# A change to a kernel

A Trainium2 kernel in Tile for eight cores. Each change is traced through the code before it is run; then its result is given, and at the end why.

## The inputs

From the reference program:

~~~python
D_MODEL = 2048
BATCH = 1
SEQ = 256
DEPTH = 2
N_A_LAYERS = max(1, DEPTH // 2)
N_B_LAYERS = DEPTH - N_A_LAYERS
D_SGU = D_MODEL
SGU_CHUNK = 128
SGU_GROUPS = 16
SGU_GROUP_DIM = D_SGU // SGU_GROUPS
HEAD_DIM = 128
N_HEADS = D_MODEL // HEAD_DIM
MOBA_BLOCK = 256
MOBA_TOPK = 3
Q_CHUNK = 8
D_FF = -(-8 * D_MODEL // (3 * 256)) * 256
EPS = 1e-6
kernel_name = "yoco_sgu_moba_hybrid"
_drawn_inputs = setup_float32
def setup_float32(seed: int = 0) -> dict:
    key = jax.random.key(0)
    ks = iter(jax.random.split(key, 32))
    f32 = jnp.float32
    nrm = lambda shape, scale: jax.random.normal(next(ks), shape, f32) * scale
    gain = lambda shape: 1.0 + 0.02 * jax.random.normal(next(ks), shape, f32)
    return {
        "x": jax.random.normal(next(ks), (BATCH, SEQ, D_MODEL), f32),
        "a_norm": gain((N_A_LAYERS, D_MODEL)),
        "a_w_in": nrm((N_A_LAYERS, D_MODEL, 2 * D_SGU), D_MODEL ** -0.5),
        "a_ln_g": gain((N_A_LAYERS, D_SGU)),
        "a_ln_b": nrm((N_A_LAYERS, D_SGU), 0.02),
        "a_w_s": nrm((N_A_LAYERS, SGU_GROUPS, SGU_CHUNK, SGU_CHUNK), SGU_CHUNK ** -0.5),
        "a_b_s": gain((N_A_LAYERS, SGU_GROUPS, SGU_CHUNK)),
        "a_w_out": nrm((N_A_LAYERS, D_SGU, D_MODEL), D_SGU ** -0.5),
        "kv_norm": gain((D_MODEL,)),
        "w_k": nrm((D_MODEL, D_MODEL), D_MODEL ** -0.5),
        "w_v": nrm((D_MODEL, D_MODEL), D_MODEL ** -0.5),
        "k_norm": gain((HEAD_DIM,)),
        "b_norm": gain((N_B_LAYERS, D_MODEL)),
        "b_w_q": nrm((N_B_LAYERS, D_MODEL, D_MODEL), D_MODEL ** -0.5),
        "b_q_norm": gain((N_B_LAYERS, HEAD_DIM)),
        "b_w_o": nrm((N_B_LAYERS, D_MODEL, D_MODEL), D_MODEL ** -0.5),
        "ffn_norm": gain((DEPTH, D_MODEL)),
        "ffn_w_gate": nrm((DEPTH, D_MODEL, D_FF), D_MODEL ** -0.5),
        "ffn_w_up": nrm((DEPTH, D_MODEL, D_FF), D_MODEL ** -0.5),
        "ffn_w_down": nrm((DEPTH, D_FF, D_MODEL), D_FF ** -0.5),
    }
def setup_float32(seed=0):
    import zlib
    import numpy as np
    out = dict(_drawn_inputs(seed))
    spreads = {}
    factors = {'a_norm': 3.049,
     'a_ln_g': 7.11,
     'a_ln_b': 6.998,
     'a_b_s': 4.636,
     'kv_norm': 8.0,
     'k_norm': 8.0,
     'b_norm': 8.0,
     'b_q_norm': 8.0,
     'ffn_norm': 3.37}
    for name, (base, spread) in spreads.items():
        noise = np.random.default_rng([zlib.crc32(name.encode()), seed]).standard_normal(out[name].shape)
        drawn = base * np.exp(spread * noise) if base else spread * noise
        out[name] = __import__('jax').numpy.asarray(drawn.astype(out[name].dtype))
    for name, factor in factors.items():
        out[name] = (out[name] * factor).astype(out[name].dtype)
    return out
def setup_inputs():
    return {k: jnp.asarray(v).astype(jnp.bfloat16) for k, v in setup_float32(0).items()}
~~~

## The kernel

This version passes the check below.

~~~python
from concourse import mybir, bass, masks
CORES = ("core_a", "core_b", "hbm")
EPS = 1e-6
def input_shard_spec():
    return {
        "a_ln_g": (None, CORES),
        "a_ln_b": (None, CORES),
        "a_w_s": (None, CORES, None, None),
        "a_b_s": (None, CORES, None),
        "a_w_out": (None, None, CORES),
        "w_k": (None, CORES),
        "w_v": (None, CORES),
        "b_w_q": (None, None, CORES),
        "b_w_o": (None, None, CORES),
        "ffn_norm": (None, CORES),
        "ffn_w_gate": (None, None, CORES),
        "ffn_w_up": (None, None, CORES),
    }
def kernel(tc, ins, outs):
    nc = tc.nc
    BF, F32, HF = mybir.dt.bfloat16, mybir.dt.float32, mybir.dt.float16
    A = mybir.ActivationFunctionType
    O = mybir.AluOpType
    X = mybir.AxisListType.X
    ET = mybir.EngineType
    CH = (0, 1)
    RSQ = 2048 ** -0.5
    import contextlib
    with contextlib.ExitStack() as es:
        wp = es.enter_context(tc.sbuf_pool(name="wp", bufs=1))
        sp = es.enter_context(tc.sbuf_pool(name="sp", bufs=2))
        mm = es.enter_context(tc.psum_pool(name="mm", bufs=4))
        tr = es.enter_context(tc.psum_pool(name="tr", bufs=2))
        st = es.enter_context(tc.psum_pool(name="st", bufs=2))
        es.enter_context(tc.manual_schedule(engines={ET.PE, ET.Activation, ET.DVE, ET.Pool, ET.SP}))
        win_t = wp.tile([128, 8192], BF, name="win")
        win = win_t[:].rearrange("p (k c) -> p k c", c=512)
        wout = wp.tile([128, 16, 256], BF, name="wout")
        gu = wp.tile([128, 16, 1408], BF, name="gu")
        dn = wp.tile([128, 12288], BF, name="dn")
        qh = wp.tile([128, 12288], BF, name="qh")
        wo = wout
        qkv = qh[:].rearrange("p (k c) -> p k c", c=768)
        x_t = wp.tile([128, 6144], BF, name="x_t")
        xn0 = wp.tile([128, 2048], BF, name="xn0")
        aa_t = wp.tile([128, 4096], BF, name="aa_t")
        hg = [x_t[:, 0:6144].rearrange("p (r i s) -> p r i s", r=8, i=6), qh[:, 0:6144].rearrange("p (r i s) -> p r i s", r=8, i=6)]
        dn0 = dn[:].rearrange("p (i c) -> p i c", c=2048)
        dn1 = dn[:].rearrange("p (r i c) -> p r i c", r=8, i=6)
        ag1 = [wp.tile([128, 8, 2, 128], BF, name=f"ag1_{c}") for c in CH]
        ag2 = [wp.tile([128, 8, 2, 128], BF, name=f"ag2_{c}") for c in CH]
        ag3 = [wp.tile([128, 8, 2, 128], BF, name=f"ag3_{c}") for c in CH]
        aa = [aa_t[:, c * 2048:(c + 1) * 2048].rearrange("p (j r f) -> p j r f", j=2, r=8) for c in CH]
        part_ = [win_t[:, 4096 + c * 2048:4096 + (c + 1) * 2048].rearrange("p (j r f) -> p j r f", j=2, r=8) for c in CH]
        wf = win_t[:, 0:4096].bitcast(F32)
        su_, gl_ = [wf[:, q * 768:(q + 1) * 768].rearrange("p (i s) -> p i s", i=6) for q in range(2)]
        pe_ = wf[:, 1536:2048].rearrange("p (h k) -> p h k", h=2)
        ga = [t[:].rearrange("p r i f -> p r (i f)") for t in ag3]
        bnr = [wp.tile([128, 8, 6], F32, name=f"bnr{c}") for c in CH]
        srow = [[wp.tile([8, 128], F32, name=f"srow{k}_{c}") for c in CH] for k in range(3)]
        ident = wp.tile([128, 128], BF, name="ident")
        idf = wp.tile([128, 128], F32, name="idf")
        ones = wp.tile([128, 128], BF, name="ones")
        onesf = wp.tile([128, 128], F32, name="onesf")
        tri = wp.tile([128, 128], F32, name="tri")
        cmask = wp.tile([128, 128], BF, name="cmask")
        masks.make_identity(nc, ident[:])
        warm = gu[:, 15, 0:512]
        nc.vector.memset(warm, 1.0)
        for _ in range(14):
            wps = st.tile([128, 512], F32, name="wps", tag="st")
            nc.tensor.matmul(wps[:], lhsT=warm[:, 0:128], rhs=warm, start=True, stop=True)
        nc.vector.memset(onesf[:], 1.0)
        nc.vector.memset(ones[:], 1.0)
        shared = [qh, x_t, *ag1, *ag2, *ag3, aa_t, *bnr, *srow[0], *srow[1], *srow[2]]
        NS = 40
        cc = es.enter_context(tc.collective(replica_groups=[list(range(8))], shared_outs=[t[:] for t in shared], sems=NS))
        sems = list(cc.sems)
        def bcast(dst, src, tens, pat="R p i s -> S p R i s", kind="repeat"):
            sem = sems.pop(0)
            inc = cc.remote_dma_broadcast_einops(dst, src, remote_sem=sem, **{kind: pat})
            cc.wait_inc(sem, inc, acquire=[dst])
        masks.make_identity(nc, idf[:])
        mh = wp.tile([128, 4], F32, name="mh")
        nc.vector.memset(mh[:], -0.5)
        def rsqrt(o, i, n=1):
            nc.gpsimd.tensor_tensor(o, i, mh[:, 0:n], O.pow)
        def bcast_row(r):
            d = sp.tile([128, 128], F32, name="dg", tag="w5", bufs=3)
            nc.vector.tensor_scalar(d[:], idf[:], r, None, O.mult)
            rp = st.tile([128, 512], F32, name="rp", tag="st")
            nc.tensor.matmul(rp[:, 0:128], lhsT=onesf[:], rhs=d[:], start=True, stop=True)
            return rp
        masks.make_causal_mask(nc, cmask[:], -1e30)
        nc.gpsimd.memset(tri[:], 1.0)
        nc.gpsimd.affine_select(out=tri[:], in_=tri[:], compare_op=O.is_ge, fill=0.0, base=0, pattern=[[1, 128]], channel_multiplier=-1)
        x = ins["x"][0]
        nc.scalar.preload_act_table(A.Gelu_apprx_tanh)
        xn = [xn0[:], x_t[:, 0:2048]]
        for h in range(2):
            nc.sync.dma_start(out=xn[0][:, h * 1024:(h + 1) * 1024], in_=x[0:128, h * 1024:(h + 1) * 1024])
        pid = nc.sync.partition_id()
        G = wp.tile([54, 128], BF, name="G")
        rowv = lambda a: a.rearrange("(r f) -> r f", f=128)
        nc.scalar.dma_start(out=G[0:16, :], in_=rowv(ins["a_norm"][0]))
        ws = wp.tile([128, 2, 128], BF, name="ws")
        lng = wp.tile([128, 256], BF, name="lng")
        lnb = wp.tile([128, 256], BF, name="lnb")
        bsr = wp.tile([1, 256], BF, name="bsr")
        def late_loads(part):
            if part == 0:
                nc.gpsimd.dma_start(out=ws[:], in_=ins["a_w_s"][0].rearrange("g t s -> t g s"))
                nc.gpsimd.dma_start(out=G[48:52, :], in_=ins["ffn_norm"].rearrange("l (r f) -> (l r) f", f=128))
                nc.gpsimd.dma_start(out=bsr[:], in_=ins["a_b_s"][0].flatten().unsqueeze(0))
                return
            nc.gpsimd.dma_start(out=lng[:], in_=ins["a_ln_g"][0].partition_broadcast(128))
            nc.gpsimd.dma_start(out=lnb[:], in_=ins["a_ln_b"][0].partition_broadcast(128))
            nc.gpsimd.dma_start(out=G[16:32, :], in_=rowv(ins["b_norm"][0]))
            nc.gpsimd.dma_start(out=G[32:48, :], in_=rowv(ins["kv_norm"]))
            nc.gpsimd.dma_start(out=G[52:53, :], in_=rowv(ins["k_norm"]))
            nc.gpsimd.dma_start(out=G[53:54, :], in_=rowv(ins["b_q_norm"][0]))
        kview = lambda a: a.rearrange("(k p) c -> p k c", p=128)
        xown = [wp.tile([128, 256], BF, name=f"xown{c}") for c in CH]
        def load_k(dst, src, step):
            for k in range(0, 16, step):
                nc.sync.dma_start(out=dst[:, k:k + step, :], in_=src[:, k:k + step, :])
        wi = kview(ins["a_w_in"][0])
        for k in range(0, 16, 4):
            if k == 12:
                nc.sync.dma_start(out=xn[1], in_=x[128:256, :])
            for h in range(2):
                nc.sync.dma_start(out=win[:, k:k + 4, h * 256:(h + 1) * 256],
                                  in_=wi[:, k:k + 4, bass.ds(pid * 256 + h * 2048, 256)])
        for c in CH:
            nc.sync.dma_start(out=xown[c][:], in_=x[c * 128:(c + 1) * 128, bass.ds(pid * 256, 256)])
        load_k(wout, kview(ins["a_w_out"][0]), 4)
        def load_gu(l):
            g, u = kview(ins["ffn_w_gate"][l]), kview(ins["ffn_w_up"][l])
            for (lo, hi), (ul, uh) in (((0, 256), (0, 320)), ((256, 704), (320, 704))):
                st_ = 4 if hi == 256 else 2
                for k in range(0, 16, st_):
                    nc.sync.dma_start(out=gu[:, k:k + st_, lo:hi], in_=g[:, k:k + st_, lo:hi])
                    nc.sync.dma_start(out=gu[:, k:k + st_, 704 + ul:704 + uh], in_=u[:, k:k + st_, ul:uh])
        load_gu(0)
        for i in range(5):
            nc.sync.dma_start(out=dn0[:, i, :], in_=ins["ffn_w_down"][0][bass.ds(pid * 704 + i * 128, 128), :])
        nc.sync.dma_start(out=dn0[0:64, 5, :], in_=ins["ffn_w_down"][0][bass.ds(pid * 704 + 640, 64), :])
        for j, w in enumerate((ins["b_w_q"][0], ins["w_k"], ins["w_v"])):
            wv = kview(w)
            for k in range(0, 16, 4):
                nc.sync.dma_start(out=qkv[:, k:k + 4, j * 256:(j + 1) * 256], in_=wv[:, k:k + 4, :])
        gT = wp.tile([128, 54], F32, name="gT")
        an, bn, kvn, fn, kg, qg = gT[:, 0:16], gT[:, 16:32], gT[:, 32:48], gT[:, 48:52], gT[:, 52:53], gT[:, 53:54]
        def gains(lo, hi):
            p = tr.tile([128, 1024], BF, name="gtp", tag="tr")
            nc.tensor.transpose(p[:, 0:hi], G[0:hi, :], ident[0:hi, 0:hi])
            nc.vector.tensor_copy(gT[:, lo:hi], p[:, lo:hi])
        xT, rsn, rsb, cmp_ = [None, None], [None, None], [None, None], [None, None]
        rr_ = [None, None]
        def stage0_ss(c):
            ss = sp.tile([128, 2], F32, name="ss")
            junk = ag3[c][:].rearrange("p r i s -> p (r i s)")
            nc.scalar.activation(junk[:, 0:1024], xn[c][:, 0:1024], A.Square, scale=RSQ, accum_out=ss[:, 0:1])
            nc.vector.scalar_tensor_tensor(junk[:, 1024:2048], xn[c][:, 1024:2048], 1.0 / 2048, xn[c][:, 1024:2048], O.mult, O.mult, accum_out=ss[:, 1:2])
            m = sp.tile([128, 1], F32, name="rm")
            nc.vector.scalar_tensor_tensor(m[:], ss[:, 0:1], EPS, ss[:, 1:2], O.add, O.add)
            r = sp.tile([128, 1], F32, name="rr")
            rsqrt(r[:], m[:])
            rr_[c] = r
        def stage0(c):
            r = rr_[c]
            if c == 0:
                gains(0, 16)
            db = sp.tile([128, 128], BF, name="db")
            nc.vector.tensor_scalar(db[:], ident[:], r[:], None, O.mult)
            xT[c] = x_t[:, 2048 + c * 2048:2048 + (c + 1) * 2048].bitcast(HF).rearrange("p (k s) -> p k s", k=16)
            for h in range(4):
                p = tr.tile([128, 4, 128], F32, name="xtp", tag="tr")
                for k in range(4):
                    nc.tensor.matmul(p[:, k, :], lhsT=xn[c][:, (h * 4 + k) * 128:(h * 4 + k + 1) * 128], rhs=db[:], start=True, stop=True)
                if h % 2 == 0:
                    nc.vector.tensor_tensor(xT[c][:, h * 4:h * 4 + 4, :], p[:],
                                            an[:, h * 4:h * 4 + 4].unsqueeze(2).to_broadcast([128, 4, 128]), O.mult)
                else:
                    for k in range(4):
                        nc.scalar.activation(xT[c][:, h * 4 + k, :], p[:, k, :], A.Copy, scale=an[:, h * 4 + k:h * 4 + k + 1])
            rb = sp.tile([128, 1], BF, name="rb")
            nc.vector.tensor_copy(rb[:], r[:])
            rf = sp.tile([128, 1], F32, name="rf")
            nc.vector.tensor_copy(rf[:], rb[:])
            nc.vector.reciprocal(rf[:], rf[:])
            rsn[c] = wp.tile([128, 1], F32, name=f"rsn{c}")
            nc.vector.tensor_tensor(rsn[c][:], rf[:], r[:], O.mult)
        def stage0b(c):
            rp = bcast_row(rsn[c][:])
            rsb[c] = wp.tile([128, 128], F32, name=f"rsb{c}")
            nc.vector.tensor_copy(rsb[c][:], rp[:, 0:128])
        uT, vv, xo = [None] * 2, [None] * 2, [None] * 2
        def stage1(c):
            up = mm.tile([128, 512], F32, name="up", tag="mm")
            vp = mm.tile([128, 512], F32, name="vp", tag="mm")
            for k in range(16):
                f = dict(start=k == 0, stop=k == 15)
                for m in range(2):
                    nc.tensor.matmul(up[:, m * 128:(m + 1) * 128], lhsT=win[:, k, m * 128:(m + 1) * 128], rhs=xT[c][:, k, :],
                                     start=k == 0 and m == 0, stop=k == 15 and m == 1)
                nc.tensor.matmul(vp[:, 0:256], lhsT=xT[c][:, k, :], rhs=win[:, k, 256:512], **f)
                if k == 4:
                    stage0b(c)
                if k == 10 and c == 0:
                    stage0_ss(1)
                if k % 4 == 3 and k < 15:
                    yield "pe", 1.05
            vv[c] = sp.tile([128, 256], F32, name=f"vv{c}", tag="vv")
            nc.scalar.activation(vv[c][:], vp[:, 0:256], A.Gelu_apprx_tanh, scale=rsn[c][:])
            bs = sp.tile([128, 6], F32, name="bs")
            nc.vector.bn_stats(bs[:], vv[c][:])
            bcast(bnr[c][:], bs[:], bnr[c], "R p f -> S p R f")
            ut = sp.tile([128, 256], F32, name="ut", tag="w1", bufs=2)
            nc.vector.tensor_tensor(ut[:].rearrange("p (m s) -> p m s", m=2), up[:, 0:256].rearrange("p (m s) -> p m s", m=2),
                                    rsb[c][:].unsqueeze(1).to_broadcast([128, 2, 128]), O.mult)
            uT[c] = sp.tile([128, 256], F32, name=f"uT{c}", tag="uT")
            nc.scalar.activation(uT[c][:], ut[:], A.Gelu_apprx_tanh)
            yield "pe", 1.05
            yield "lat", 3.7
            yield from stage_mix(c)
        xg = [None] * 2
        def make_xg(c, r, gain):
            xg[c] = sp.tile([128, 2, 128], F32, name=f"xg{c}", tag=f"xg{c}", bufs=1)
            for m in range(2):
                nc.vector.tensor_scalar(xg[c][:, m, :], r[:, m, :], gain[:, m:m + 1], None, O.mult)
        def own_x(c):
            p = tr.tile([128, 2, 128], BF, name="xop", tag="tr")
            for m in range(2):
                nc.tensor.transpose(p[:, m, :], xown[c][:, m * 128:(m + 1) * 128], ident[:])
            xo[c] = sp.tile([128, 2, 128], F32, name=f"xo{c}", tag=f"xr{c}")
            nc.vector.tensor_copy(xo[c][:], p[:])
            make_xg(c, xo[c], fn[:, 0:2])
        wT = wp.tile([128, 2, 128], BF, name="wT")
        def setup_ws():
            p = tr.tile([128, 2, 128], BF, name="wsp", tag="tr")
            for g in range(2):
                nc.tensor.transpose(p[:, g, :], ws[:, g, :], ident[:])
            nc.vector.tensor_tensor(wT[:], p[:], tri[:].unsqueeze(1).to_broadcast([128, 2, 128]), O.mult)
        def stage_mix(c):
            mp = mm.tile([128, 512], F32, name="mp", tag="mm")
            for g in range(2):
                nc.tensor.matmul(mp[:, g * 128:(g + 1) * 128], lhsT=ones[0:1, :], rhs=bsr[:, g * 128:(g + 1) * 128], start=g == 0, stop=False)
            ag = sp.tile([128, 2], F32, name="ag")
            nc.vector.bn_aggr(ag[:], bnr[c][:])
            rs = sp.tile([128, 1], F32, name="rs")
            nc.vector.tensor_scalar(ag[:, 1:2], ag[:, 1:2], EPS, None, O.add)
            rsqrt(rs[:], ag[:, 1:2])
            t = sp.tile([128, 256], F32, name="nt", tag="w1", bufs=2)
            nc.vector.scalar_tensor_tensor(t[:], vv[c][:], ag[:, 0:1], lng[:], O.subtract, O.mult)
            n = sp.tile([128, 256], HF, name="nn", tag="w3", bufs=3)
            nc.vector.scalar_tensor_tensor(n[:], t[:], rs[:], lnb[:], O.mult, O.add)
            yield "lat", 1.3
            for g in range(2):
                nc.tensor.matmul(mp[:, g * 128:(g + 1) * 128], lhsT=n[:, g * 128:(g + 1) * 128], rhs=wT[:, g, :], start=False, stop=g == 1)
            y = sp.tile([128, 2, 128], BF, name="y", tag="snd", bufs=4)
            nc.vector.tensor_tensor(y[:].rearrange("p g t -> p (g t)"), mp[:, 0:256], uT[c][:], O.mult)
            bcast(ag1[c][:], y[:], ag1[c])
            yield "pe", 0.2
        mb, rn = [None] * 2, [None] * 2
        def stats(c, r, srow_c, nat=False):
            yield "lat", 0.8
            sq = sp.tile([128, 2, 128], BF, name="sq", tag="w3", bufs=3)
            nc.scalar.activation(sq[:], r[:], A.Square, scale=RSQ)
            p = st.tile([128, 512], F32, name="sqp", tag="st")
            for m in range(2):
                nc.tensor.matmul(p[0:1, 0:128], lhsT=ones[:, 0:1], rhs=sq[:, m, :], start=m == 0, stop=m == 1)
            rr = sp.tile([1, 128], F32, name="srs")
            nc.vector.tensor_copy(rr[:], p[0:1, 0:128])
            bcast(srow_c[:], rr[:], srow_c, "R p f -> S (R p) f")
            yield "lat", 4.5
            p = st.tile([128, 512], F32, name="rsp", tag="st")
            nc.tensor.matmul(p[:, 0:1], lhsT=srow_c[:], rhs=onesf[0:8, 0:1], start=True, stop=True)
            m = sp.tile([128, 1], F32, name="rm")
            nc.vector.tensor_scalar(m[:], p[:, 0:1], EPS, None, O.add)
            rn[c] = sp.tile([128, 1], F32, name="rn")
            rsqrt(rn[c][:], m[:])
            if nat:
                mb[c] = sp.tile([128, 2], F32, name="mb")
                nc.vector.tensor_scalar(mb[c][:, 0:1], m[:], EPS, None, O.mult)
                nc.vector.tensor_tensor(mb[c][:, 1:2], m[:], rn[c][:], O.mult)
            yield "lat", 1.2
            rp = bcast_row(rn[c][:])
            rsb[c] = sp.tile([128, 128], F32, name="rsb_")
            nc.vector.tensor_copy(rsb[c][:], rp[:, 0:128])
            yield "pe", 0.3
            yield "set", ("rsb", c)
        xr = [None] * 2
        def stage_out(c, w, src, dst, gain, srow_c, name, res):
            p = mm.tile([128, 512], F32, name="op", tag="mm")
            s = sp.tile([128, 2, 128], BF, name="sx", tag="snd", bufs=4)
            for m in range(2):
                for k in range(16):
                    nc.tensor.matmul(p[:, m * 128:(m + 1) * 128], lhsT=w[:, k, m * 128:(m + 1) * 128],
                                     rhs=src[:, k // 2, k % 2, :], start=k == 0, stop=k == 15)
                nc.vector.scalar_tensor_tensor(s[:, m, :], p[:, m * 128:(m + 1) * 128], gain[:, m:m + 1], xg[c][:, m, :], O.mult, O.add)
                if m == 0:
                    yield "pe", 1.05
            bcast(dst[:], s[:], dst)
            r = sp.tile([128, 2, 128], F32, name=f"{name}{c}", tag=f"xr{c}")
            nc.vector.tensor_tensor(r[:], p[:, 0:256].rearrange("p (m s) -> p m s", m=2), res[:], O.add)
            xr[c] = r
            yield "pe", 1.05
            yield "clear", ("rsb", c)
            yield "spawn", stats(c, r, srow_c)
        hT = [None] * 2
        def stage_gu(c, src, srow_c, l):
            h = hT[c] = sp.tile([128, 6, 128], BF, name="hT")
            su = su_
            ga_ = gl_
            def evac(i, p):
                P = 128 if i < 5 else 64
                g = sp.tile([128, 128], F32, name="sc", tag="w5", bufs=3)
                nc.vector.tensor_tensor(g[0:P, :], p[0:P, 0:128], rsb[c][0:P, :], O.mult)
                t = sp.tile([128, 128], F32, name="tt")
                nc.scalar.activation(t[0:P, :], g[0:P, :], A.Tanh, scale=0.5)
                if i < 5:
                    nc.vector.tensor_tensor(su[64:128, i, :], p[0:64, 128:256], rsb[c][0:64, :], O.mult)
                    nc.vector.tensor_tensor(su[0:64, i + 1, :], p[64:128, 128:256], rsb[c][64:128, :], O.mult)
                else:
                    nc.vector.tensor_tensor(su[0:64, 0, :], p[64:128, 0:128], rsb[c][64:128, :], O.mult)
                nc.vector.scalar_tensor_tensor(ga_[0:P, i, :], t[0:P, :], 1.0, g[0:P, :], O.add, O.mult)
                if i > 0:
                    nc.vector.scalar_tensor_tensor(h[0:P, i, :], ga_[0:P, i, :], 0.5, su[0:P, i, :], O.mult, O.mult)
                if i == 5:
                    nc.vector.scalar_tensor_tensor(h[:, 0, :], ga_[:, 0, :], 0.5, su[:, 0, :], O.mult, O.mult)
                if l == 0 and not c:
                    pass
                if l == 1 and i in (2, 4):
                    bcast(hg[c][:, :, i - 1:i + 1, :], h[:, i - 1:i + 1, :], qh)
                if l == 1 and i == 5:
                    bcast(hg[c][:, :, 0, :], h[:, 0, :], qh, "R p s -> S p R s")
                    bcast(hg[c][0:64, :, 5, :], h[0:64, 5, :], qh, "R p s -> S p R s")
            todo = []
            for i in range(6):
                if l == 0 and c == 0:
                    yield "at", (0, 23.0, 26.0, 31.0, 33.0, 35.0)[i]
                p = mm.tile([128, 512], F32, name="gp", tag="mm")
                cols = (i * 128, 768 + i * 128) if i < 5 else (640,)
                for m, lo in enumerate(cols):
                    for k in range(16):
                        nc.tensor.matmul(p[:, m * 128:(m + 1) * 128], lhsT=gu[:, k, lo:lo + 128],
                                         rhs=src[:, k // 2, k % 2, :], start=k == 0, stop=k == 15)
                todo.append((i, p))
                if ("rsb", c) in flags:
                    for a in todo:
                        evac(*a)
                    todo = []
                elif i == 1:
                    yield "pe", 2.1
                    yield "wait", ("rsb", c)
                    for a in todo:
                        evac(*a)
                    todo = []
                    continue
                if l == 0:
                    scale_qkv()
                yield "pe", 2.1 if i < 5 else 1.05
            assert not todo
        def stage_down0(c):
            h = hT[c]
            part = part_[c]
            for j in range(2):
                for b in range(2):
                    p = mm.tile([128, 512], F32, name="dp", tag="mm")
                    for r in range(4):
                        m = 2 * (4 * b + r) + j
                        for i in (1, 2, 3, 4, 5, 0):
                            K = 128 if i < 5 else 64
                            nc.tensor.matmul(p[:, r * 128:(r + 1) * 128], lhsT=dn0[0:K, i, m * 128:(m + 1) * 128], rhs=h[0:K, i, :],
                                             start=i == 1, stop=i == 0)
                    dst = part[:, j, 4 * b:4 * b + 4, :].rearrange("p r s -> p (r s)")
                    if b == 0:
                        nc.scalar.activation(dst, p[:], A.Copy)
                    else:
                        nc.scalar.activation(dst[:, 0:256], p[:, 0:256], A.Copy)
                        nc.vector.tensor_copy(dst[:, 256:512], p[:, 256:512])
                    if b == 1:
                        bcast(aa[c][:, j, :, :], part[:, j, :, :], aa[c], "R p S f -> S p R f", "rearrange")
                    yield "pe", 1.6
        def stage_sum0(c, dst, srow_c):
            r = sp.tile([128, 2, 128], F32, name=f"x2_{c}", tag=f"xr{c}")
            s = sp.tile([128, 2, 128], BF, name="sx", tag="snd", bufs=4)
            for j in range(2):
                red = sp.tile([128, 128], F32, name="red", tag="w5", bufs=3)
                nc.vector.tensor_reduce(red[:], aa[c][:, j, :, :].rearrange("p r s -> p s r"), X, O.add)
                nc.vector.tensor_tensor(s[:, j, :], red[:], xr[c][:, j, :], O.add)
                nc.vector.tensor_tensor(r[:, j, :], red[:], xr[c][:, j, :], O.add)
                if j == 0:
                    yield "lat", 1.6
            bcast(dst[:], s[:], dst)
            xr[c] = r
            make_xg(c, r, fn[:, 2:4])
            yield "clear", ("rsb", c)
            yield "spawn", stats(c, r, srow_c, True)
        kT = wp.tile([128, 2, 256], HF, name="kT")
        vN = wp.tile([128, 2, 256], BF, name="vN")
        qT, rq = [None] * 2, [None] * 2
        QKG = wp.tile([128, 1], F32, name="QKG")
        sk = [0]
        def scale_qkv():
            if sk[0] == 0:
                nc.vector.tensor_scalar(QKG[:], qg, kg, 128 ** -0.5, O.mult, O.mult)
            for k in (sk[0], sk[0] + 1):
                if k < 16:
                    nc.vector.tensor_scalar(qkv[:, k, 0:256], qkv[:, k, 0:256], bn[:, k:k + 1], None, O.mult)
                    nc.vector.tensor_scalar(qkv[:, k, 256:768], qkv[:, k, 256:768], kvn[:, k:k + 1], None, O.mult)
            sk[0] += 2
        def stage_qkv(c, src):
            p = mm.tile([128, 4, 128], F32, name="qp", tag="mm")
            for m in range(4):
                for k in range(16):
                    nc.tensor.matmul(p[:, m, :], lhsT=qkv[:, k, m * 128:(m + 1) * 128], rhs=src[:, k // 2, k % 2, :], start=k == 0, stop=k == 15)
                if m < 3:
                    yield "pe", 1.05
            sq = sp.tile([128, 4, 128], BF, name="qsq", bufs=1)
            nc.scalar.activation(sq[:], p[:], A.Square, scale=128 ** -0.5)
            yield "pe", 1.05
            pv = mm.tile([128, 512], F32, name="pv", tag="mm")
            for k in range(16):
                nc.tensor.matmul(pv[:, 0:256], lhsT=src[:, k // 2, k % 2, :], rhs=qkv[:, k, 512:768], start=k == 0, stop=k == 15)
                if k == 7:
                    yield "pe", 1.05
            yield "pe", 1.05
            p2 = st.tile([128, 512], F32, name="qp2", tag="st")
            for m in range(4):
                nc.tensor.matmul(p2[:, m:m + 1], lhsT=sq[:, m, :], rhs=ones[:, 0:1], start=True, stop=True)
            yield "wait", ("rsb", c)
            t = sp.tile([128, 4], F32, name="qt", bufs=1)
            nc.vector.tensor_scalar(t[:], p2[:, 0:4], mb[c][:, 0:1], None, O.add)
            rq[c] = sp.tile([128, 4], F32, name="rq")
            rsqrt(rq[c][:], t[:], 4)
            ks = sp.tile([128, 2, 128], F32, name="ks", bufs=1)
            nc.scalar.activation(ks[:], p[:, 2:4, :], A.Copy, scale=QKG[:])
            qT[c] = sp.tile([128, 2, 128], HF, name="qT")
            nc.vector.tensor_tensor(qT[c][:], p[:, 0:2, :], rsb[c][:].unsqueeze(1).to_broadcast([128, 2, 128]), O.mult)
            nc.scalar.activation(vN[:, c, :], pv[:, 0:256], A.Copy, scale=rn[c][:])
            dk = sp.tile([128, 2, 128], F32, name="dk", bufs=1)
            for h in range(2):
                nc.vector.tensor_scalar(dk[:, h, :], idf[:], rq[c][:, 2 + h:3 + h], None, O.mult)
            nc.vector.tensor_scalar(rq[c][:, 0:2], rq[c][:, 0:2], mb[c][:, 1:2], None, O.mult)
            yield "lat", 1.5
            kb = st.tile([128, 512], F32, name="kb", tag="st")
            nc.tensor.matmul(kb[:, 0:256], lhsT=onesf[:], rhs=dk[:], start=True, stop=True)
            nc.vector.tensor_tensor(kT[:, :, c * 128:(c + 1) * 128], kb[:, 0:256].rearrange("p (h s) -> p h s", h=2), ks[:], O.mult)
            yield "pe", 0.5
            yield "set", ("kT", c)
            yield "lat", 0.6
        def stage_attn(c):
            nk = c + 1
            s = tr.tile([128, 2, nk * 128], F32, name="sp", tag="tr")
            for h in range(2):
                for k in range(nk):
                    d = k == c
                    nc.tensor.matmul(s[:, h, k * 128:(k + 1) * 128], lhsT=qT[c][:, h, :], rhs=kT[:, h, k * 128:(k + 1) * 128], start=True, stop=not d)
                    if d:
                        nc.tensor.matmul(s[:, h, k * 128:(k + 1) * 128], lhsT=ident[:], rhs=cmask[:], start=False, stop=True)
            nm = sp.tile([128, 2], F32, name="nm")
            nc.vector.tensor_reduce(nm[:], s[:], X, O.max, negate=True)
            nc.vector.tensor_tensor(nm[:], nm[:], rq[c][:, 0:2], O.mult)
            pe = pe_
            rs = sp.tile([128, 2], F32, name="rsum")
            for h in range(2):
                nc.scalar.activation(pe[:, h, 0:nk * 128], s[:, h, :], A.Exp, bias=nm[:, h:h + 1], scale=rq[c][:, h:h + 1], accum_out=rs[:, h:h + 1])
            ri = sp.tile([128, 2], F32, name="ri")
            nc.vector.reciprocal(ri[:], rs[:])
            pb = sp.tile([128, 2, 256], BF, name="pb", bufs=1)
            for h in range(2):
                nc.vector.tensor_scalar(pb[:, h, 0:nk * 128], pe[:, h, 0:nk * 128], ri[:, h:h + 1], None, O.mult)
            yield "lat", 2.2
            pp = tr.tile([128, 2, nk, 128], BF, name="pp", tag="tr")
            for h in range(2):
                for k in range(nk):
                    nc.tensor.transpose(pp[:, h, k, :], pb[:, h, k * 128:(k + 1) * 128], ident[:])
            pT = sp.tile([128, 2, nk, 128], BF, name=f"pT{c}", bufs=1)
            nc.vector.tensor_copy(pT[:], pp[:])
            yield "lat", 0.6
            o = tr.tile([128, 512], F32, name="ov", tag="tr")
            for h in range(2):
                for k in range(nk):
                    nc.tensor.matmul(o[:, h * 128:(h + 1) * 128], lhsT=vN[:, k, h * 128:(h + 1) * 128], rhs=pT[:, h, k, :], start=k == 0, stop=k == nk - 1)
            ob = sp.tile([128, 2, 128], BF, name="ob", tag="snd", bufs=4)
            nc.vector.tensor_copy(ob[:].rearrange("p g t -> p (g t)"), o[:, 0:256])
            bcast(ag1[c][:], ob[:], ag1[c])
            yield "pe", 0.3
        x3n = [None] * 2
        def x3nat(c, r):
            p = tr.tile([128, 512], F32, name="x3p", tag="tr")
            for m in range(2):
                nc.tensor.transpose(p[:, m * 128:(m + 1) * 128], r[:, m, :], idf[:])
            x3n[c] = sp.tile([128, 256], F32, name=f"x3n{c}", tag="vv")
            nc.scalar.activation(x3n[c][:], p[:, 0:256], A.Copy)
        def stage_down1(c):
            p = mm.tile([128, 512], F32, name="fp", tag="mm")
            for i in (1, 2, 3, 4, 0, 5):
                K = 128 if i < 5 else 64
                for r in range(8):
                    nc.tensor.matmul(p[:, 0:256], lhsT=hg[c][0:K, r, i, :], rhs=dn1[0:K, r, i, :], start=i == 1 and r == 0, stop=i == 5 and r == 7)
                yield "pe", 1.05
            f = sp.tile([128, 256], BF, name="fin", tag="snd", bufs=4)
            nc.vector.tensor_tensor(f[:], p[:, 0:256], x3n[c][:], O.add)
            bcast(ga[c], f[:], ga[c], "R p f -> S p R f")
            nc.sync.dma_start(out=outs[0][0][c * 128:(c + 1) * 128, :], in_=ga[c].rearrange("p r f -> p (r f)"))
        flags = set()
        def weave(threads):
            now, live = 0.0, []
            for pr, g in enumerate(threads):
                live.append([0.0, pr, g, None])
            while live:
                ok = [t for t in live if t[3] is None or t[3] in flags]
                assert ok, "weave: every thread waits"
                rdy = [t for t in ok if t[0] <= now + 0.15]
                if not rdy:
                    now = min(t[0] for t in ok)
                    continue
                t = min(rdy, key=lambda t: t[1])
                t[3] = None
                try:
                    what, v = next(t[2])
                except StopIteration:
                    live.remove(t)
                    continue
                if what == "pe":
                    now += v
                    t[0] = now
                elif what == "lat":
                    t[0] = now + v
                elif what == "at":
                    t[0] = max(now, v)
                elif what == "set":
                    flags.add(v)
                elif what == "clear":
                    flags.discard(v)
                elif what == "wait":
                    t[3] = v
                elif what == "spawn":
                    live.append([now, t[1] - 10, v, None])
        LAG = 3.3
        def chain(c):
            if c == 0:
                yield "at", 6.5
            yield from stage1(c)
            if c == 0:
                yield "set", "s1"
            yield "lat", LAG
            if c == 1:
                nc.scalar.preload_act_table(A.Tanh)
            yield from stage_out(c, wout, ag1[c], ag2[c], fn[:, 0:2], srow[0][c], "x1_", xo[c])
            if c == 1:
                load_k(wo, kview(ins["b_w_o"][0]), 4)
            yield "lat", LAG
            yield from stage_gu(c, ag2[c], srow[0][c], 0)
            yield "set", ("gu0", c)
            if c == 1:
                load_gu(1)
            yield "lat", 1.0
            yield "at", 45.0
            yield from stage_down0(c)
            if c == 1:
                dd = ins["ffn_w_down"][1]
                for r in range(8):
                    nc.sync.dma_start(out=dn1[:, r, 0:5, :], in_=dd[r * 704:r * 704 + 640, bass.ds(pid * 256, 256)].rearrange("(i p) c -> p i c", p=128))
                    nc.sync.dma_start(out=dn1[0:64, r, 5, :], in_=dd[r * 704 + 640:r * 704 + 704, bass.ds(pid * 256, 256)])
            yield "lat", 1.8
            yield from stage_sum0(c, ag3[c], srow[1][c])
            yield "lat", LAG
            yield from stage_qkv(c, ag3[c])
            yield "wait", ("kT", 0)
            yield from stage_attn(c)
            yield "lat", LAG
            yield from stage_out(c, wo, ag1[c], ag2[c], fn[:, 2:4], srow[2][c], "x3_", xr[c])
            yield "lat", LAG
            yield from stage_gu(c, ag2[c], srow[2][c], 1)
            x3nat(c, xr[c])
            yield "lat", LAG
            yield from stage_down1(c)
        late_loads(0)
        stage0_ss(0)
        late_loads(1)
        stage0(0)
        def chainB():
            yield "at", 10.7
            stage0(1)
            yield "pe", 1.2
            yield from chain(1)
        def side():
            yield "at", 12.0
            gains(16, 54)
            setup_ws()
            own_x(0)
            own_x(1)
            yield "pe", 0.4
        weave([chain(0), chainB(), side()])
~~~

## The check

Each version is built for the chip and then run in the instruction-level simulator with its race detector on. The run must end, and the outputs must be finite and agree with the reference within bounds. A version can fail by a data race, a semaphore race, a deadlock, NaN or inf, wrong values, a read of memory that it has not written, or a refusal by the build. The simulator fills memory that was never written with NaN and refuses most reads of bytes that still belong to an earlier tile. Tile gives a tile its slot at its first write; tiles of one tag take their slots in the order in which the code first writes them, while other ready work may be reordered; a deadlock over slots is found when the kernel is built.

## Change 1, to the kernel above

~~~diff
--- before.py
+++ after.py
@@ -121,34 +121,42 @@
             nc.gpsimd.dma_start(out=G[53:54, :], in_=rowv(ins["b_q_norm"][0]))
         kview = lambda a: a.rearrange("(k p) c -> p k c", p=128)
         xown = [wp.tile([128, 256], BF, name=f"xown{c}") for c in CH]
+        wlist = []
+        def wd(o, i):
+            d = nc.sync.dma_start(out=o, in_=i)
+            if len(wlist) >= 4:
+                tc.add_manual_dep(d.ins, wlist[-4].ins.name,
+                                  mybir.DependencyInfo(mybir.DependencyClass.Sync, mybir.DependencyReason.DATA), reason="weight queue depth")
+            wlist.append(d)
         def load_k(dst, src, step):
             for k in range(0, 16, step):
-                nc.sync.dma_start(out=dst[:, k:k + step, :], in_=src[:, k:k + step, :])
+                wd(dst[:, k:k + step, :], src[:, k:k + step, :])
         wi = kview(ins["a_w_in"][0])
         for k in range(0, 16, 4):
             if k == 12:
-                nc.sync.dma_start(out=xn[1], in_=x[128:256, :])
-            for h in range(2):
-                nc.sync.dma_start(out=win[:, k:k + 4, h * 256:(h + 1) * 256],
-                                  in_=wi[:, k:k + 4, bass.ds(pid * 256 + h * 2048, 256)])
+                wd(xn[1], x[128:256, :])
+            for h in range(2):
+                wd(win[:, k:k + 4, h * 256:(h + 1) * 256],
+                                  wi[:, k:k + 4, bass.ds(pid * 256 + h * 2048, 256)])
         for c in CH:
-            nc.sync.dma_start(out=xown[c][:], in_=x[c * 128:(c + 1) * 128, bass.ds(pid * 256, 256)])
+            wd(xown[c][:], x[c * 128:(c + 1) * 128, bass.ds(pid * 256, 256)])
         load_k(wout, kview(ins["a_w_out"][0]), 4)
         def load_gu(l):
             g, u = kview(ins["ffn_w_gate"][l]), kview(ins["ffn_w_up"][l])
             for (lo, hi), (ul, uh) in (((0, 256), (0, 320)), ((256, 704), (320, 704))):
                 st_ = 4 if hi == 256 else 2
                 for k in range(0, 16, st_):
-                    nc.sync.dma_start(out=gu[:, k:k + st_, lo:hi], in_=g[:, k:k + st_, lo:hi])
-                    nc.sync.dma_start(out=gu[:, k:k + st_, 704 + ul:704 + uh], in_=u[:, k:k + st_, ul:uh])
+                    wd(gu[:, k:k + st_, lo:hi], g[:, k:k + st_, lo:hi])
+                    wd(gu[:, k:k + st_, 704 + ul:704 + uh], u[:, k:k + st_, ul:uh])
         load_gu(0)
-        for i in range(5):
-            nc.sync.dma_start(out=dn0[:, i, :], in_=ins["ffn_w_down"][0][bass.ds(pid * 704 + i * 128, 128), :])
-        nc.sync.dma_start(out=dn0[0:64, 5, :], in_=ins["ffn_w_down"][0][bass.ds(pid * 704 + 640, 64), :])
+        for i in range(6):
+            n = 128 if i < 5 else 64
+            for h in range(2):
+                wd(dn0[0:n, i, h * 1024:(h + 1) * 1024], ins["ffn_w_down"][0][bass.ds(pid * 704 + i * 128, n), h * 1024:(h + 1) * 1024])
         for j, w in enumerate((ins["b_w_q"][0], ins["w_k"], ins["w_v"])):
             wv = kview(w)
             for k in range(0, 16, 4):
-                nc.sync.dma_start(out=qkv[:, k:k + 4, j * 256:(j + 1) * 256], in_=wv[:, k:k + 4, :])
+                wd(qkv[:, k:k + 4, j * 256:(j + 1) * 256], wv[:, k:k + 4, :])
         gT = wp.tile([128, 54], F32, name="gT")
         an, bn, kvn, fn, kg, qg = gT[:, 0:16], gT[:, 16:32], gT[:, 32:48], gT[:, 48:52], gT[:, 52:53], gT[:, 53:54]
         def gains(lo, hi):
@@ -292,18 +300,21 @@
             yield "set", ("rsb", c)
         xr = [None] * 2
         def stage_out(c, w, src, dst, gain, srow_c, name, res):
-            p = mm.tile([128, 512], F32, name="op", tag="mm")
+            pm = []
             s = sp.tile([128, 2, 128], BF, name="sx", tag="snd", bufs=4)
             for m in range(2):
+                p = mm.tile([128, 512], F32, name="op", tag="mm")
+                pm.append(p)
                 for k in range(16):
-                    nc.tensor.matmul(p[:, m * 128:(m + 1) * 128], lhsT=w[:, k, m * 128:(m + 1) * 128],
+                    nc.tensor.matmul(p[:, 0:128], lhsT=w[:, k, m * 128:(m + 1) * 128],
                                      rhs=src[:, k // 2, k % 2, :], start=k == 0, stop=k == 15)
-                nc.vector.scalar_tensor_tensor(s[:, m, :], p[:, m * 128:(m + 1) * 128], gain[:, m:m + 1], xg[c][:, m, :], O.mult, O.add)
+                nc.vector.scalar_tensor_tensor(s[:, m, :], p[:, 0:128], gain[:, m:m + 1], xg[c][:, m, :], O.mult, O.add)
                 if m == 0:
                     yield "pe", 1.05
             bcast(dst[:], s[:], dst)
             r = sp.tile([128, 2, 128], F32, name=f"{name}{c}", tag=f"xr{c}")
-            nc.vector.tensor_tensor(r[:], p[:, 0:256].rearrange("p (m s) -> p m s", m=2), res[:], O.add)
+            for m in range(2):
+                nc.vector.tensor_tensor(r[:, m, :], pm[m][:, 0:128], res[:, m, :], O.add)
             xr[c] = r
             yield "pe", 1.05
             yield "clear", ("rsb", c)
@@ -358,8 +369,6 @@
                         evac(*a)
                     todo = []
                     continue
-                if l == 0:
-                    scale_qkv()
                 yield "pe", 2.1 if i < 5 else 1.05
             assert not todo
         def stage_down0(c):
@@ -382,6 +391,8 @@
                         nc.vector.tensor_copy(dst[:, 256:512], p[:, 256:512])
                     if b == 1:
                         bcast(aa[c][:, j, :, :], part[:, j, :, :], aa[c], "R p S f -> S p R f", "rearrange")
+                    if c == 1:
+                        scale_qkv()
                     yield "pe", 1.6
         def stage_sum0(c, dst, srow_c):
             r = sp.tile([128, 2, 128], F32, name=f"x2_{c}", tag=f"xr{c}")
@@ -406,11 +417,12 @@
         def scale_qkv():
             if sk[0] == 0:
                 nc.vector.tensor_scalar(QKG[:], qg, kg, 128 ** -0.5, O.mult, O.mult)
-            for k in (sk[0], sk[0] + 1):
+            for k in range(sk[0], sk[0] + 4):
                 if k < 16:
                     nc.vector.tensor_scalar(qkv[:, k, 0:256], qkv[:, k, 0:256], bn[:, k:k + 1], None, O.mult)
-                    nc.vector.tensor_scalar(qkv[:, k, 256:768], qkv[:, k, 256:768], kvn[:, k:k + 1], None, O.mult)
-            sk[0] += 2
+                    nc.vector.tensor_scalar(qkv[:, k, 256:512], qkv[:, k, 256:512], kvn[:, k:k + 1], None, O.mult)
+                    nc.scalar.activation(qkv[:, k, 512:768], qkv[:, k, 512:768], A.Copy, scale=kvn[:, k:k + 1])
+            sk[0] += 4
         def stage_qkv(c, src):
             p = mm.tile([128, 4, 128], F32, name="qp", tag="mm")
             for m in range(4):
@@ -564,8 +576,8 @@
             if c == 1:
                 dd = ins["ffn_w_down"][1]
                 for r in range(8):
-                    nc.sync.dma_start(out=dn1[:, r, 0:5, :], in_=dd[r * 704:r * 704 + 640, bass.ds(pid * 256, 256)].rearrange("(i p) c -> p i c", p=128))
-                    nc.sync.dma_start(out=dn1[0:64, r, 5, :], in_=dd[r * 704 + 640:r * 704 + 704, bass.ds(pid * 256, 256)])
+                    wd(dn1[:, r, 0:5, :], dd[r * 704:r * 704 + 640, bass.ds(pid * 256, 256)].rearrange("(i p) c -> p i c", p=128))
+                    wd(dn1[0:64, r, 5, :], dd[r * 704 + 640:r * 704 + 704, bass.ds(pid * 256, 256)])
             yield "lat", 1.8
             yield from stage_sum0(c, ag3[c], srow[1][c])
             yield "lat", LAG
~~~

### Trace

1. The hunks, in order.
 - `wd` wraps the sync DMAs with a Sync dependency on the fourth earlier weight DMA. It covers `win`, `xn[1]`, `xown`, `wout`, `gu`, `dn0` and `qkv`.
 - The `dn0` loads become six rows in two halves of 1024 columns.
 - `stage_out` takes two `mm` tiles, one per `m`.
 - `stage_gu` loses its `scale_qkv()` call.
 - `stage_down0` gains `scale_qkv()` when `c == 1`.
 - `scale_qkv` does four `k` per call, with columns 512:768 on the scalar engine.
 - The `dn1` loads go through `wd`.

2. `wd`: can the added dependency close a cycle? `wlist[-4]` is always an earlier DMA on the same sync queue. DMA 5 waits for DMA 1, and the last waits for the one four before it. Every edge points backward in issue order, so no instruction waits on a later one through it. The `dn0` halves cover columns 0:1024 and 1024:2048 for `n` = 128, and for 64 at `i` = 5. These are the same bytes as before. Closed.

3. `stage_out` PSUM. `mm` has 4 slots. The `m` = 0 tile lives across `yield "pe", 1.05`, as the single tile did. The `m` = 1 tile is written, evacuated and read for `r` without a yield in between. The other chain holds at most two `mm` tiles: `gu` tiles 0 and 1 before `yield "wait", ("rsb", c)`, `up`/`vp`, or `qp`/`pv`. The maximum is 2 + 2 = 4, which fits. Each vector operand list has one PSUM input (`pm[m][:, 0:128]`); `res` and `xg` are in SBUF. Writing columns 0:128 with start at `k == 0` in a bank of its own is a complete accumulation group. Closed.

4. New scalar-engine operand: `nc.scalar.activation(qkv[:, k, 512:768], ..., A.Copy, scale=kvn[:, k:k + 1])`. It is SBUF to SBUF with a [128,1] fp32 scale, which the Trainium skill's ScalarE page allows as a per-partition pointer operand. Columns 256:512 and 512:768 are disjoint between the two engines. Legal.

5. Coverage of `scale_qkv`: 2 values of `j` times 2 of `b` gives 4 calls, with `sk` 0, 4, 8, 12, so `k` runs 0 to 15. Complete. The first call also writes `QKG`. The question is whether all four calls are emitted before chain 0's `stage_qkv`, which reads `qkv` and, in `ks`, `scale=QKG[:]`. No flag ties the two; only the clock in `weave` does, so it is run by hand.

6. Weave, early part.
 - Chain 0 starts at 6.5; three yields and the last `pe` bring `now` to 10.7, then lat 3.7 sets 14.4.
 - Chain B takes `stage0(1)` to 11.9 and three `stage1` yields to 15.05. Chain 0 enters the mix and sleeps to 16.35. Chain B ends `stage1` at 16.1 and sleeps to 19.8. Side runs to 16.5.
 - Chain 0 ends the mix at 16.7 and sleeps to 20.0. Chain B's mix sleeps from 19.8 to 21.1.
 - Chain 0's `stage_out` runs 20.0 to 22.1, spawns `stats`, and sleeps to 25.4. Chain B ends its mix at 22.3 and sleeps to 25.6.

7. Layer-0 gate/up.
 - Chain 0 goes at 25.4: `i` = 0 to 27.5, `i` = 1 to 29.6. Its `stats` sets `rsb` at 29.9.
 - Chain 0 has the better priority and is always ready: `i` = 2 to 32.0, 34.1, 36.2, and 37.25 after `i` = 5. It then sleeps and meets `yield "at", 45.0`.
 - Chain 1's `stage_out` runs 37.25 to 39.35 and sleeps to 42.65. Its `i` = 0 ends at 44.75, `i` = 1 at 46.85. `stats` of chain 1 sets its flag at 47.15.

8. The crossing.
 - At 47.15 chain 0 is past 45 and has priority: four `stage_down0` yields of 1.6 bring `now` to 53.55. `c` is 0, so none of them calls `scale_qkv`. It sleeps to 55.35.
 - Chain 1 does `i` = 2 to 55.65. Chain 0 does `stage_sum0` `j` = 0 and sleeps to 57.25. Chain 1 does `i` = 3 to 57.75.
 - Chain 0 finishes `stage_sum0`, spawns `stats`, and sleeps `LAG` to 61.05. Chain 1 does `i` = 4 to 59.85 and `i` = 5 to 60.9, then `lat 1.0` to about 61.9.
 - At 61.05 chain 0 enters `stage_qkv`. Chain 1 has not entered `stage_down0`, so `sk[0]` is still 0.

9. Can chain 1 slip in before `ks`? Chain 0 yields six `pe` of 1.05, to about 67.35, and each leaves it ready with priority 0 over chain 1's 1. Its `stats` thread, priority -10, wakes near 64.35, sleeps 1.2, then spends 0.3 and sets `("rsb", 0)` near 67.65 before chain 0 reaches its wait. The wait therefore passes at once. Chain 0 emits the `qt` add, `rsqrt`, and `nc.scalar.activation(ks[:], p[:, 2:4, :], A.Copy, scale=QKG[:])`. Its first `lat` comes after that line. Chain 1's first `scale_qkv` is emitted later.

10. In the passing code the calls sat in `stage_gu`: five from chain 0 by `i` = 5, then chain 1's `i` = 0, 2 and 3. Eight calls of two reach `k` = 15 by 57.75, before 61.05. That agrees with the model in steps 6 to 9.

11. Consequences. `QKG` is a `wp` tile whose only writer is the `sk[0] == 0` branch, so chain 0's `ks` reads it with no earlier write in emitted order; a dependency tracker can only order the later write behind that read. Chain 0's sixteen-`k` matmuls also read `qkv` without the `bn`/`kvn` gains, which would give finite wrong values. The margin is several microseconds, so rounding at 61.05 does not alter it.

12. Weighing. The queue-depth chain and the extra PSUM tile close. Unscaled weights are certain but silent until the comparison; the read of never-written `QKG` is equally certain and stops the run earlier. The forecast is a failure by a read of unwritten memory, with wrong values as the lesser alternative.

Verdict before the run: it reads memory that it has not written, or goes out of bounds (chance of passing: 4 in 100).

### Result

The version read memory that it had not written, or went out of bounds.

~~~text
concourse.bass_interp.WorkerFailure: Worker process crashed during simulation: 1 (exit code 1), 2 (exit code 1), 3 (exit code 1), 4 (exit code 1), 5 (exit code 1), 6 (exit code 1), 7 (exit code 1), 8 (exit code 1)
Worker 1 raised RuntimeError: Attempt to read data for sbuf tensor QKG_269 (id: 46) accessed memory that's uninitialized
(The other workers' errors are in this exception's `raised`, and on stderr.)
~~~

## Trying a fix

Steps 8 to 11 hold: all eight workers crashed, and worker 1 names `QKG_269` (id 46), the tile that `ks` reads unwritten. The four calls must precede `stage_qkv` of chain 0. Guarding them with `c == 0` puts them earlier in that same generator, whatever the clock.

~~~diff
--- before.py
+++ after.py
@@ -392,5 +392,5 @@
                     if b == 1:
                         bcast(aa[c][:, j, :, :], part[:, j, :, :], aa[c], "R p S f -> S p R f", "rearrange")
-                    if c == 1:
+                    if c == 0:
                         scale_qkv()
                     yield "pe", 1.6
~~~

Chain 0 makes two times two calls in `stage_down0`, covering `k` 0 to 15 once and writing `QKG` before its `stage_qkv`. Chain 1 reaches its own `stage_qkv` later. `gains(16, 54)` and the `qkv` loads are emitted earlier. No yield or tile moves, so slot order is as before. The remaining risk is a fault past the old crash, in the two-tile `stage_out` or the queue dependencies; counts of at most four `mm` tiles make it small. Chance of passing: 90 in 100.

The patched version passed the check.

The pass shows that the unwritten `QKG` read is gone and that the check finds no second fault behind it; the patched version was not run on a chip. The try's "Steps 8 to 11 hold" is too wide: the end of step 8, the flag time in step 9 and the margin in step 11 are wrong, as told below, though the cause that they reach is right. The patch cures the fault: for chain 0 the order now follows from its own generator. It gives up only the placement of the scaling in chain 1. Chain 1's `stage_qkv` still relies on `weave`'s clock and priorities; a flag set after the fourth call and awaited in `stage_qkv` would mend that. No run tested the other hunks alone.

## Why change 1 failed

The rule comes from the code: instructions take the order in which `weave` emits them, and nothing in `stage_qkv` waits for the scaling. In the passing kernel chain 0's own layer-0 `stage_gu` wrote `QKG` and scaled `k` 0 to 9 before its `stage_qkv`; timing alone protected the rest, since chain 1's layer-0 `stage_gu` made the last three calls before chain 0 was due.

On a chip (not run) harm follows from the code: `QKG` would hold leftover bytes, and chain 0 would use weights without `bn` and `kvn`.

The trace in hindsight. The forecast was right, and by the real cause. Steps 8 and 9 decided it. The clock recounts the same up to 60.9: 25.4, 37.25, 47.15, 53.55, 60.9. The end of step 8 misses the 0.15 tolerance: in double precision 60.9 + 0.15 equals the 61.05 of chain 0 here, so chain 0 enters `stage_qkv` at 60.9, and chain 1 does not take its `"lat", 1.0` before chain 0 first sleeps, after `ks`. The flag of step 9 is then set at about 66.45, not 67.65; the conclusion holds.

Step 11 is false in "The margin is several microseconds": had chain 1 taken its sleep at 60.9, it would have woken at 61.9, only 0.85 after 61.05. What keeps it out until `ks` is chain 0's priority, since its `"pe"` yields and the satisfied `"wait"` leave it ready throughout.

The failing run settles that neither the `wd` edges nor the second `mm` tile stopped the build, and that the `QKG` read came before any output comparison; its unscaled products were not compared. The patched version keeps both hunks and passes.

To carry over. When a shared preparation step moves from several interleaved threads into one, replay the scheduler's clock and priorities, and check that every thread reading its results is emitted after it or waits on a flag it sets.
